# A change to a kernel

A Trainium2 kernel in Tile. Each change is traced through the code before it is run; then its result is given, and at the end why.

## The inputs

From the reference program:

~~~python
D_MODEL = 1024
BATCH = 1
SEQ = 512
DEPTH = 2
GRID_W = 64
CTX_LEN = 256
N_BRANCH = 4
D_BR = D_MODEL // 2
NORM_EPS = 1e-6
RWKV_HEADS = 8
RWKV_HEAD = D_BR // RWKV_HEADS
RWKV_DECAY_LORA = 64
RWKV_AAA_LORA = 64
RWKV_GN_EPS = 64e-5
SSD_HEADS = 8
SSD_HEADDIM = D_BR // SSD_HEADS
SSD_STATE = 128
SSD_GROUPS = 2
SSD_CONV = 3
SSD_CHUNK = 128
SSD_CONV_DIM = D_BR + 2 * SSD_GROUPS * SSD_STATE
HY_ORDER = 2
HY_SHORT = 3
HY_FILTER_WIDTH = 64
HY_BANDS = 16
HY_EMB = 1 + 2 * HY_BANDS
HY_TARGET = 1e-2
HY_FAST_DECAY = 0.3
HY_SLOW_DECAY = 1.5
HY_SHIFT = 0.05
RET_HEADS = 8
RET_HEAD = D_BR // RET_HEADS
RET_CHUNK = 128
RET_GN_EPS = 1e-5
ROPE_BASE = 10000.0
IN_SPLITS = (3 * D_BR, 2 * RWKV_DECAY_LORA, 2 * RWKV_AAA_LORA, D_BR,
             SSD_CONV_DIM, 2 * SSD_HEADS, D_BR,
             (HY_ORDER + 1) * D_BR, D_BR,
             3 * D_BR, D_BR)
N_IN = sum(IN_SPLITS)
kernel_name = 'hybrid_rwkv7_ssd_hyena_retention_dit'
~~~

The reference program's inputs, by name, type and shape:

~~~text
x: float32 [1, 512, 1024]
c: float32 [1, 1024]
ctx: float32 [1, 256, 1024]
c_ctx: float32 [1024]
norm_w: float32 [2, 1024]
ada_w: float32 [2, 1024, 3072]
ada_b: float32 [2, 3072]
in_w: float32 [2, 1024, 7952]
rwkv_mu: float32 [2, 3, 512]
rwkv_w0: float32 [2, 2, 512]
rwkv_w2: float32 [2, 2, 64, 512]
rwkv_a0: float32 [2, 2, 512]
rwkv_a2: float32 [2, 2, 64, 512]
rwkv_k_k: float32 [2, 512]
rwkv_k_a: float32 [2, 512]
rwkv_r_k: float32 [2, 8, 64]
rwkv_gn_w: float32 [2, 512]
rwkv_gn_b: float32 [2, 512]
ssd_conv_w: float32 [2, 1024, 3]
ssd_conv_b: float32 [2, 1024]
ssd_dt_bias: float32 [2, 2, 8]
ssd_a_log: float32 [2, 2, 8]
ssd_d: float32 [2, 8]
ssd_norm_w: float32 [2, 512]
hy_conv_w: float32 [2, 1536, 3]
hy_conv_b: float32 [2, 1536]
hy_w1: float32 [2, 33, 64]
hy_b1: float32 [2, 64]
hy_w2: float32 [2, 64, 64]
hy_b2: float32 [2, 64]
hy_w3: float32 [2, 64, 1024]
hy_freq: float32 [2, 64]
hy_bias: float32 [2, 2, 512]
ret_log_decay: float32 [2, 2, 8]
ret_gn_w: float32 [2, 512]
ret_gn_b: float32 [2, 512]
merge_w: float32 [2, 1024, 4096]
merge_b: float32 [2, 4096]
branch_w: float32 [2, 4, 512, 1024]
out_w: float32 [2, 1024, 1024]
final_norm_w: float32 [1024]
~~~

## The kernel

This version passes the check below. Parts that the changes do not touch are left out, as marked.

~~~python
import math
import numpy as np
import concourse.bass as bass
from concourse import mybir
F32 = mybir.dt.float32
F32R = mybir.dt.float32r
BF16 = mybir.dt.bfloat16
AF = mybir.ActivationFunctionType
ALU = mybir.AluOpType
PSUM = bass.MemoryType.PSUM
DRAM = bass.MemoryType.DRAM
NOSYNC = mybir.DependencyInfo(mybir.DependencyClass.NoSync, mybir.DependencyReason.DATA)
D = 1024
T_LAT, T_CTX, T = 512, 256, 768
CDEC = math.exp(-0.5)
IN_TILES = [c * 128 for c in range(26)] + [3344 + c * 128 for c in range(36)]
TI = dict(r=0, k=4, v=8, zw=12, za=13, ga=14, x=18, B=22, C=24, zs=26, hy=30, gh=42, rq=46, rk=50, rv=54, gr=58)
COLS = {}
NCOLS = 0
# ... lines 20 to 22 left out
    COLS[_n] = (NCOLS, _w)
# ... lines 24 to 27 left out
def consts():
# ... lines 29 to 60 left out
    for nm, n in (("l", T_LAT), ("c", T_CTX)):
        N, nf, hj = 3 * n // 2, 3 * n // 4, n // 2
        kp = 128 if n == 512 else 96
        th = 2 * np.pi * (np.arange(nf) + 0.5) / N
        a = (np.arange(hj) + 0.5)[:, None] * th[None, :]
        c["F" + nm] = np.stack([np.cos(a), np.sin(a)], axis=1).reshape(hj // 128, 128, 2, nf).transpose(1, 2, 0, 3).astype(np.float32)
        b = th[:, None] * np.arange(hj + 1)[None, :]
        g = (2.0 / N) * np.stack([np.cos(b), np.sin(b)], axis=1)
        c["G" + nm] = g.reshape(nf // kp, kp, 2, hj + 1).transpose(1, 2, 0, 3).astype(np.float32)
        j = np.arange(hj)
        tix = np.concatenate([hj + j, hj - 1 - j])
        jf = tix.astype(np.float32)
# ... lines 73 to 79 stand in the diff
    f = {k: np.asarray(v) for k, v in inp.items()}
    a = {}
    w = f["in_w"].reshape(L, 8, 128, 7952).transpose(0, 2, 1, 3)
    a["in_w"] = np.stack([w[..., c:c + 128] for c in IN_TILES], axis=1)
    a["dt_w"] = w[..., 3328:3344]
# ... lines 85 to 91 stand in the diff
    cols = []
    for l in range(L):
        p = dict(norm_w=colmat(f["norm_w"][l]), mu=colmat(f["rwkv_mu"][l]), w0=colmat(f["rwkv_w0"][l]), a0=colmat(f["rwkv_a0"][l]),
                 k_k=colmat(f["rwkv_k_k"][l]), k_a=colmat(f["rwkv_k_a"][l]), r_k=colmat(f["rwkv_r_k"][l]),
                 rgw=colmat(f["rwkv_gn_w"][l]), rgb=colmat(f["rwkv_gn_b"][l]),
                 scw=f["ssd_conv_w"][l].reshape(8, 128, 3).transpose(1, 0, 2).reshape(128, 24), scb=colmat(f["ssd_conv_b"][l]),
                 sd=colmat(np.repeat(f["ssd_d"][l], 64)), snw=colmat(f["ssd_norm_w"][l]),
                 hcw=f["hy_conv_w"][l].reshape(12, 128, 3).transpose(1, 0, 2).reshape(128, 36), hcb=colmat(f["hy_conv_b"][l]),
# ... lines 100 to 104 left out
                 adab=colmat(f["ada_b"][l]), hyv=np.tile(np.stack([f["hy_b1"][l], f["hy_b2"][l], f["hy_freq"][l]], axis=-1), (2, 1)))
        cols.append(np.concatenate([p[n] for n in COLS], axis=1))
# ... lines 107 to 119 left out
class K:
# ... lines 121 to 123 left out
        self.V, self.S, self.G, self.P = nc.vector, nc.scalar, nc.gpsimd, nc.tensor
    def tile(self, pool, shape, dt=F32, tag=None, bufs=None):
        self.n += 1
        kw = {}
        bufs = bufs or self.BUFS.get(tag)
        if bufs is not None:
# ... lines 130 to 139 stand in the diff
        return Ps(self.pst(tag, shape))
    def mm(self, ps, out, lhsT, rhs, tr=False):
        p0, n = out.start_partition(), out.partition_size()
        q = set(range(p0 // 32, (p0 + n - 1) // 32 + 1))
        start = not (q & ps.started)
        assert start or q <= ps.started
        ps.started |= q
        i = self.P.matmul(out, lhsT, rhs, start=start, stop=True, skip_group_check=True, is_transpose=tr or None)
        if ps.last is not None:
            self.tc.add_manual_dep(i.ins, ps.last, NOSYNC, reason="bank order")
        ps.last = i.ins.name
        return i
    def transpose(self, ps, out, in_):
        return self.mm(ps, out, in_, self.ident[: in_.partition_size(), : in_.partition_size()], tr=True)
    def split(self, hi, lo, src, scale=None, heng=None, leng=None):
        if scale is None:
            (heng or self.S).copy(out=hi, in_=src) if heng is None else heng.tensor_copy(out=hi, in_=src)
            (leng or self.V).tensor_tensor(out=lo, in0=src, in1=hi.bitcast(F32), op=ALU.subtract)
        else:
            self.S.activation(out=hi, in_=src, func=AF.Copy, scale=scale)
            self.V.scalar_tensor_tensor(out=lo, in0=src, scalar=scale, in1=hi.bitcast(F32), op0=ALU.mult, op1=ALU.subtract)
    def weights(self, src, K, N):
        raw = self.tile(self.wpool, [128, K, N], F32, "wraw512")
        self.nc.sync.dma_start(out=raw[:], in_=src)
        hi = self.tile(self.wpool, [128, K, N], F32R, "whi512")
        lo = self.tile(self.wpool, [128, K, N], F32R, "wlo512")
        self.split(hi[:], lo[:], raw[:])
        return hi, lo
    def dense(self, srcs, uh, ul, segs, M=128):
        out = {t0: self.pst("dl" if n > 256 else "dc", [128, n]) for t0, n in segs}
        nk = len(srcs) * 4
        for j, src in enumerate(srcs):
# ... lines 172 to 179 left out
        src = self.a["in_w"][l, ti]
# ... lines 181 to 190 left out
        self.ones = self.tile(c, [128, 128], F32, "ones")
# ... lines 192 to 194 left out
    def load_stream(self, c):
        self.xps = []
        for i in range(2):
            t = self.tile(c, [128, T + 4], F32, f"xp{i}")
            self.G.memset(t[:, 0:1], 0.0)
            self.G.memset(t[:, 513:515], 0.0)
            self.G.memset(t[:, 771:772], 0.0)
            self.xps.append(t)
        self.nxp = 0
    def load_rwkv(self, c):
        self.maska = self.tile(c, [128, 2, 128], F32, "maska")
        self.nc.sync.dma_start(out=self.maska[:], in_=self.a["maska"])
        self.reset = self.tile(c, [128, T], BF16, "reset")
        self.V.memset(self.reset[:], 1.0)
        self.V.memset(self.reset[:].rearrange("p (c t) -> p c t", t=64)[:, :, 0:1], 0.0)
# ... lines 210 to 215 left out
        for t0, n in segs:
# ... lines 217 to 223 left out
        self.S.activation(out=y, in_=x, func=AF.Abs_reciprocal_sqrt)
        self.V.tensor_tensor(out=t, in0=y, in1=y, op=ALU.mult)
        self.V.scalar_tensor_tensor(out=t, in0=x, scalar=-0.5, in1=t, op0=ALU.mult, op1=ALU.mult)
        self.V.scalar_tensor_tensor(out=y, in0=t, scalar=1.5, in1=y, op0=ALU.add, op1=ALU.mult)
        return y_
    def cond(self):
        self.cs = self.tile(self.cpool, [128, 8, 2], F32, "cs")
        th = self.tile(self.cpool, [128, 8, 2], F32, "cth")
        self.nc.sync.dma_start(out=self.cs[:], in_=self.a["cond"])
        self.S.activation(out=th[:], in_=self.cs[:], func=AF.Tanh, scale=0.5)
        self.V.scalar_tensor_tensor(out=self.cs[:], in0=th[:], scalar=1.0, in1=self.cs[:], op0=ALU.add, op1=ALU.mult)
# ... lines 235 to 262 stand in the diff
        self.V.scalar_tensor_tensor(out=self.scalec[:], in0=self.modc[l][:, 8:16, :], scalar=1.0,
                                    in1=self.col("norm_w", 0, 8).unsqueeze(2).to_broadcast([128, 8, 2]), op0=ALU.add, op1=ALU.mult)
    def layer_cols(self, l):
        self.cols = self.cols2[l]
        self.dc = self.tile(self.lpool, [128, 64], F32, "dcols")
        self.mbh = self.tile(self.lpool, [128, 32], F32, "mbh")
        V = self.V
        V.tensor_scalar(out=self.dc[:, 0:12], in0=self.col("mu", 0, 12), scalar1=-1.0, scalar2=1.0, op0=ALU.mult, op1=ALU.add)
        V.tensor_scalar(out=self.dc[:, 12:24], in0=self.col("mu", 0, 12), scalar1=0.5, scalar2=None, op0=ALU.mult)
        V.tensor_scalar(out=self.dc[:, 24:40], in0=self.col("w0", 0, 16), scalar1=0.5, scalar2=None, op0=ALU.mult)
        V.tensor_scalar(out=self.dc[:, 44:48], in0=self.col("sd", 0, 4), scalar1=0.5, scalar2=None, op0=ALU.mult)
        V.tensor_scalar(out=self.mbh[:], in0=self.col("mb", 0, 32), scalar1=0.5, scalar2=None, op0=ALU.mult)
        V.tensor_scalar(out=self.dc[:, 40:44], in0=self.col("k_a", 0, 4), scalar1=-1.0, scalar2=2.0, op0=ALU.mult, op1=ALU.add)
    def norm_u(self, l, i, ht, p):
        s = 0 if i < 4 else 1
        sq = self.tile(p, [128, D], F32, "hsq")
        ss = self.tile(p, [128, 2], F32, "hss")
        self.S.activation(out=sq[:], in_=ht[:], func=AF.Square, accum_out=ss[:, 0:1])
        self.G.tensor_scalar(out=ss[:, 0:1], in0=ss[:, 0:1], scalar1=1.0 / D, scalar2=1e-6, op0=ALU.mult, op1=ALU.add)
        self.G.tensor_tensor(out=ss[:, 1:2], in0=ss[:, 0:1], in1=self.mhalf[:, 0:1], op=ALU.pow)
        self.V.tensor_scalar(out=sq[:], in0=ht[:], scalar1=ss[:, 1:2], scalar2=None, op0=ALU.mult)
        for h in range(2):
            ps = self.ps("cc", [128, 4, 128])
            for k in range(4):
                self.transpose(ps, ps.t[:, k, :], sq[:, (4 * h + k) * 128:(4 * h + k + 1) * 128])
            uf = self.tile(p, [128, 4, 128], F32, "uf")
            for k in range(4):
                kk = 4 * h + k
                self.S.activation(out=uf[:, k, :], in_=ps.t[:, k, :], func=AF.Identity, scale=self.scalec[:, kk, s:s + 1], bias=self.shiftc[:, kk, s:s + 1])
            hi = self.uh[:, 4 * h:4 * h + 4, i * 128:(i + 1) * 128]
            self.S.copy(out=hi, in_=uf[:])
            self.V.tensor_tensor(out=self.ul[:, 4 * h:4 * h + 4, i * 128:(i + 1) * 128], in0=uf[:], in1=hi.bitcast(F32), op=ALU.subtract)
    def headsum(self, rhs, segs):
        out = {}
        for t0, n in segs:
# ... lines 298 to 301 left out
        V, S = self.V, self.S
        q = self.tile(pool, [128, T], F32, tag)
        a, b = segs[0][0], segs[-1][0] + segs[-1][1]
        for t0, nn in segs:
            S.activation(out=q[:, t0:t0 + nn], in_=ps[t0][:, :nn], func=AF.Square)
        m = self.headsum(q, segs)
        for t0, nn in segs:
            V.tensor_scalar(out=q[:, t0:t0 + nn], in0=m[t0][:, :nn], scalar1=1.0 / 64, scalar2=eps, op0=ALU.mult, op1=ALU.add)
        r = self.newton_rsqrt(pool, tag, q[:, a:b], [128, T], n=b - a)
        for t0, nn in segs:
            V.tensor_tensor(out=y[:, t0:t0 + nn], in0=ps[t0][:, :nn], in1=r[:, t0 - a:t0 - a + nn], op=ALU.mult)
    def apply_gate(self, g, y, no):
        self.V.scalar_tensor_tensor(out=y[:, :no], in0=g[:, :no], scalar=0.5, in1=y[:, :no], op0=ALU.mult, op1=ALU.mult)
    def stream(self, l, need_ctx, items):
        V, S, G = self.V, self.S, self.G
        both = [(0, 512), (512, 256)]
        osegs = both if need_ctx else both[:1]
# ... lines 319 to 324 stand in the diff
                src = self.a["merge_w"][l, j]
            elif nm == "dt":
                src = self.a["dt_w"][l]
            else:
                src = self.a["in_w"][l, TI[nm] + j]
            M = 16 if nm == "dt" else 128
            ps = self.dense([src[:, 0:4], src[:, 4:8]], self.uh, self.ul, sg, M)
# ... lines 332 to 351 left out
            elif nm in ("x", "B", "C"):
# ... lines 353 to 355 left out
                S.activation(out=t[:, :n1], in_=g[:, :n1], func=AF.Tanh, scale=0.5)
                V.scalar_tensor_tensor(out=g[:, :n1], in0=t[:, :n1], scalar=1.0, in1=g[:, :n1], op0=ALU.add, op1=ALU.mult)
            else:
                for t0, n in sg:
                    S.activation(out=g[:M, t0:t0 + n], in_=ps[t0][:M], func=AF.Copy, scale=0.125 if nm == "rq" else 1.0)
            self.nc.sync.dma_start(out=self.pd[nm][l][j, :, :n1] if nm != "dt" else self.pd[nm][l], in_=g[:M, :n1])
    def fetch(self, l, nm, j, n, pool, tag):
# ... lines 363 to 394 stand in the diff
        S.activation(out=sq[:], in_=k[:], func=AF.Square, scale=self.col("k_k", ct))
        ss = self.headsum(sq, segs)
        x = et()
        for t0, n in segs:
            V.tensor_scalar(out=x[:, t0:t0 + n], in0=ss[t0][:, :n], scalar1=1e-12, scalar2=None, op0=ALU.max)
        y = self.newton_rsqrt(p, "et", x[:], [128, T], T)
        kk = self.tile(p, [128, T], F32, "kk")
        V.scalar_tensor_tensor(out=kk[:], in0=k[:], scalar=self.col("k_k", ct), in1=y[:], op0=ALU.mult, op1=ALU.mult)
        A = self.tile(p, [128, 48, 128], F32, "A")
        ar, kbt, vt = [], [], []
        pc = self.tile(p, [128, 12, 2], F32, "pc")
        ksum = None
        for d in range(2):
            rows = slice(64 * d, 64 * d + 64)
            def lo(z, w, func_bias):
                o = et()
                for t0, n in segs:
                    ps = self.pst("d1", [128, 512])
# ... lines 413 to 419 stand in the diff
            V.tensor_tensor_scan(out=Lc[:], data0=self.reset[:], data1=src, initial=0.0, op0=ALU.mult, op1=ALU.add)
            Pp = self.tile(p, [128, 12, 65], F32, "Pp")
            G.memset(Pp[:, :, 0:1], 1.0)
# ... lines 423 to 429 stand in the diff
            V.scalar_tensor_tensor(out=ta[:], in0=ta[:], scalar=1.0, in1=kk[:], op0=ALU.add, op1=ALU.mult)
            def rv(tile):
# ... lines 432 to 436 left out
            AR = self.tile(p, [128, 12, 2, 64], F32, "AR", bufs=3)
# ... lines 438 to 464 left out
                        ps = self.ps("cc", [128, 4, 128])
# ... lines 466 to 471 left out
            kt = self.tile(p, [128, 12, 128], F32, "KBt", bufs=2)
            for g in range(3):
                ps = self.ps("cc", [128, 4, 128])
# ... lines 475 to 482 left out
            vd = self.tile(p, [128, 6, 128], F32, "vt", bufs=2)
            for g in range(2):
                ps = self.ps("cc", [128, 3, 128])
# ... lines 486 to 493 left out
        V.scalar_tensor_tensor(out=ksum[:, :no], in0=ksum[:, :no], scalar=self.col("r_k", ct), in1=r[:, :no], op0=ALU.mult, op1=ALU.mult)
        cb = self.headsum(ksum, osegs)
        for t0, n in osegs:
# ... lines 497 to 499 left out
        B = kb[:, 0:1024].rearrange("p (t s) -> p t s", s=32)
# ... lines 501 to 524 left out
            X = self.tile(p, [128, 24, 32], F32, "et")
            for d in range(2):
                ps = self.ps("cc", [128, 12, 32])
# ... lines 528 to 532 left out
                ps = self.ps("cc", [128, 12, 32])
# ... lines 534 to 537 left out
        Y = {t0: self.ps("yl" if n > 256 else "yc", [128, n]) for t0, n in osegs}
        Z = None
# ... lines 540 to 543 left out
            UV = self.tile(p, [128, 2, 2, 64], F32, "UV")
# ... lines 545 to 547 left out
            pcm = self.tile(p, [128, 2, 128], F32, "pcm")
            G.tensor_tensor(out=pcm[:], in0=self.bones[:].unsqueeze(1).to_broadcast([128, 2, 128]), in1=pc[:, c, :].unsqueeze(2).to_broadcast([128, 2, 128]), op=ALU.mult)
            Rp = self.ps("cc", [128, 4, 64])
# ... lines 551 to 557 left out
            Rs = self.tile(p, [128, 4, 64], F32, "Rs")
            S.copy(out=Rs[hb], in_=Rp.t[hb])
            Up = self.ps("cc", [128, 4, 64])
# ... lines 561 to 566 left out
                Zp = self.ps("cc", [128, 2, 128])
                for d in range(2):
                    self.mm(Zp, Zp.t[:, d, :], kbt[d][:, slot[d], :], UV[:, d].rearrange("p h x -> p (h x)"))
                Zn = self.tile(p, [128, 2, 128], F32, "Z")
# ... lines 571 to 590 left out
        S.activation(out=y[:, :no], in_=y[:, :no], func=AF.Identity, scale=self.col("rgw", ct), bias=self.col("rgb", ct))
        V.tensor_tensor(out=y[:, :no], in0=y[:, :no], in1=bonus[:, :no], op=ALU.add)
        return y, no
    def conv3(self, xp, segs, out, w0, w1, w2, b):
        for t0, n in segs:
# ... lines 596 to 600 left out
        tc, V, S, G = self.tc, self.V, self.S, self.G
        segs = [(0, 512), (512, 256)]
        osegs = segs if need_ctx else segs[:1]
        no = T if need_ctx else 512
# ... lines 605 to 617 left out
        V.tensor_tensor(out=xr[:], in0=tp.t[:], in1=b6(self.col("dtb", 0, 16)), op=ALU.add)
        V.scalar_tensor_tensor(out=e[:], in0=xr[:], scalar=-1.0, in1=xr[:], op0=ALU.mult, op1=ALU.max)
        S.activation(out=e[:], in_=e[:], func=AF.Exp, scale=-1.0)
        V.tensor_scalar(out=z[:], in0=e[:], scalar1=2.0, scalar2=None, op0=ALU.add)
        V.reciprocal(out=z[:], in_=z[:])
        V.tensor_tensor(out=z[:], in0=z[:], in1=e[:], op=ALU.mult)
        V.tensor_tensor(out=z2[:], in0=z[:], in1=z[:], op=ALU.mult)
        V.tensor_scalar(out=q[:], in0=z2[:], scalar1=1.0 / 17, scalar2=None, op0=ALU.mult)
        for k in (15, 13, 11, 9, 7, 5, 3):
            V.scalar_tensor_tensor(out=q[:], in0=q[:], scalar=1.0 / k, in1=z2[:], op0=ALU.add, op1=ALU.mult)
        V.scalar_tensor_tensor(out=q[:], in0=q[:], scalar=1.0, in1=z[:], op0=ALU.add, op1=ALU.mult)
        V.tensor_scalar(out=xr[:], in0=xr[:], scalar1=0.0, scalar2=None, op0=ALU.max)
        dt = sm("dt")
        V.scalar_tensor_tensor(out=dt[:], in0=q[:], scalar=2.0, in1=xr[:], op0=ALU.mult, op1=ALU.add)
        adt = sm("adt")
        av = self.tile(p, [128, 16], F32, "av")
        S.activation(out=av[:], in_=self.col("alog", 0, 16), func=AF.Exp)
        V.scalar_tensor_tensor(out=adt[:], in0=dt[:], scalar=-1.0, in1=b6(av[:]), op0=ALU.mult, op1=ALU.mult)
# ... lines 636 to 763 left out
    def ret(self, l, need_ctx, p):
        tc, V, S, G = self.tc, self.V, self.S, self.G
        segs = [(0, 512), (512, 256)]
        osegs = segs if need_ctx else segs[:1]
        self.load_smask(p)
        ld = {}
        for n, sh in (("dif", [128, 2, 128]), ("xidx", [128, 2, 128]), ("zidx", [128, 2]), ("rope", [128, 2, 512])):
            ld[n] = self.tile(p, sh, F32, n)
            self.nc.sync.dma_start(out=ld[n][:], in_=self.a[n])
        Dm = self.tile(p, [128, 8, 128], F32, "Dm")
        D2 = self.tile(p, [128, 8, 128], F32, "D2")
        for d, t in ((0, Dm), (1, D2)):
            for h in range(8):
                S.activation(out=t[:, h, :], in_=ld["dif"][:, d, :], func=AF.Exp, scale=self.col("lgr", 8 * d + h))
            G.tensor_tensor(out=t[:], in0=t[:], in1=self.smask[:, d, :].unsqueeze(1).to_broadcast([128, 8, 128]), op=ALU.mult)
        V.tensor_tensor(out=Dm[:], in0=Dm[:], in1=D2[:], op=ALU.add)
        zeta = self.tile(p, [128, 2, 8], F32, "zeta")
        for d in range(2):
            S.activation(out=zeta[:, d, :], in_=self.col("lgr", 8 * d, 8), func=AF.Exp, scale=ld["zidx"][:, d:d + 1])
        gch = self.tile(p, [128, 8], F32, "gch")
        S.activation(out=gch[:], in_=self.col("lg", 0, 8), func=AF.Exp, scale=128.0)
        for ct in range(4):
            self.ret_ct(l, ct, need_ctx, p, segs, osegs, ld, Dm, zeta, gch)
    def ret_ct(self, l, ct, need_ctx, p, segs, osegs, ld, Dm, zeta, gch):
# ... lines 788 to 845 left out
        for t0, n in osegs:
# ... lines 847 to 858 left out
            for b in range(nb):
                c = t0 // 128 + b
                for h in range(2):
                    hr = slice(64 * h, 64 * h + 64)
                    self.mm(Y, Y.t[hr, b * 128:b * 128 + 128], vt[:, c, hr], att[h][:, b, :])
                for d in range(2):
                    if sin[d, c] is not None:
                        self.mm(Y, Y.t[:, b * 128:b * 128 + 128], sin[d, c][:, d, :], qx[d][:, c * 128:c * 128 + 128])
            self.groupnorm({t0: Y.t}, [(t0, n)], 1e-5, p, "rt2", y)
        S.activation(out=y[:, :no], in_=y[:, :no], func=AF.Identity, scale=self.col("tgw", ct), bias=self.col("tgb", ct))
        self.apply_gate(self.fetch(l, "gr", ct, no, p, "rt2"), y, no)
# ... lines 870 to 876 stand in the diff
        c1 = 6.28125
        c2 = float(np.float32(round((2 * math.pi - c1) * 2 ** 20) / 2 ** 20))
        c3 = 2 * math.pi - c1 - c2
        for cst in (c1, c2, c3):
            V.scalar_tensor_tensor(out=x, in0=t, scalar=-cst, in1=x, op0=ALU.mult, op1=ALU.add)
# ... lines 882 to 884 left out
    def hy_consts(self, p, names):
        shapes = dict(Fl=[128, 2, 2, 384], Gl=[128, 2, 3, 257], Fc=[128, 2, 1, 192], Gc=[96, 2, 2, 129])
        cst = {}
        for n in names:
# ... lines 889 to 895 stand in the diff
        w1 = self.tile(p, [33, 64], F32, "w1")
        w2 = self.tile(p, [64, 64], F32, "w2")
# ... lines 898 to 947 stand in the diff
            ps = self.ps(tags[cs], [128, 3, 128])
            for kt in range(nk):
                for jt in range(hj // 128):
                    self.mm(ps, ps.t[:kp, kt, :], cst["F" + nm][:, cs, jt, kt * kp:(kt + 1) * kp], src(cs, jt))
            self.S.copy(out=dst[:kp, cs, :nk], in_=ps.t[:kp, :nk])
    def hyena(self, l, need_ctx, p):
        osegs = [(0, 512), (512, 256)] if need_ctx else [(0, 512)]
        cst = self.hy_consts(p, ("Fl", "Gl", "Fc", "Gc") if need_ctx else ("Fl", "Gl"))
        for ct in range(4):
            self.hy_ct(l, ct, need_ctx, p, osegs, T if need_ctx else 512, cst)
# ... lines 958 to 1009 left out
    def merge(self, l, m, need_ctx, p, acc, first):
        V, S, G = self.V, self.S, self.G
        segs = [(0, 512), (512, 256)] if need_ctx else [(0, 512)]
        no = T if need_ctx else 512
        yh = self.tile(p, [128, 4, T], F32R, "yh")
        yl = self.tile(p, [128, 4, T], F32R, "yl")
        for ct in range(4):
            yr = self.tile(p, [128, T], F32, "yr")
            self.nc.sync.dma_start(out=yr[:, :no], in_=self.yd[m, ct, :, :no])
            self.split(yh[:, ct, :no], yl[:, ct, :no], yr[:, :no])
        for oc in range(8):
            g = self.fetch(l, "mg", m * 8 + oc, no, p, "mg")
            bp = self.dense([self.a["branch_w"][l, m, oc]], yh, yl, segs)
            for t0, n in segs:
                if first:
                    V.scalar_tensor_tensor(out=acc[:, oc, t0:t0 + n], in0=g[:, t0:t0 + n], scalar=1.0, in1=bp[t0][:, :n], op0=ALU.add, op1=ALU.mult)
                else:
                    V.scalar_tensor_tensor(out=g[:, t0:t0 + n], in0=g[:, t0:t0 + n], scalar=1.0, in1=bp[t0][:, :n], op0=ALU.add, op1=ALU.mult)
                    G.tensor_tensor(out=acc[:, oc, t0:t0 + n], in0=acc[:, oc, t0:t0 + n], in1=g[:, t0:t0 + n], op=ALU.add)
    def outp(self, l, need_ctx, acc, ah, al):
# ... lines 1030 to 1032 left out
        with self.tc.tile_pool(name=f"out{l}", bufs=1, reuse_waits="tile") as p:
# ... lines 1034 to 1067 left out
            else:
                fw = self.tile(p, [128, D], F32, "fw")
                nc.sync.dma_start(out=fw[:], in_=self.a["fnw"])
                for i in range(nt):
                    sq = self.tile(p, [128, D], F32, "hsq")
                    ss = self.tile(p, [128, 2], F32, "hss")
                    S.activation(out=sq[:], in_=hn[i][:], func=AF.Square, accum_out=ss[:, 0:1])
                    G.tensor_scalar(out=ss[:, 0:1], in0=ss[:, 0:1], scalar1=1.0 / D, scalar2=1e-6, op0=ALU.mult, op1=ALU.add)
# ... lines 1076 to 1091 stand in the diff
            return tc.tile_pool(name=name, bufs=1, reuse_waits="tile", side=side, **kw)
        with tc.tile_pool(name="const", bufs=1) as self.cpool, tc.tile_pool(name="layer", bufs=1) as self.lpool, \
                tc.tile_pool(name="dram", bufs=1, space=DRAM) as dp:
            self.modd = [self.tile(dp, [16, 128], F32, f"modd{l}") for l in range(2)]
            self.yd = self.tile(dp, [4, 4, 128, T], F32, "yd")
            self.hd = self.tile(dp, [6, 128, D], F32, "hd")
            self.hfd = [self.tile(dp, [4, 2, 2, 128, 2, 3, 128], F32, f"hfd{l}") for l in range(2)]
            self.pd = {n: [self.tile(dp, [c, 128, T] if n != "dt" else [16, T], F32, f"pd{n}{l}") for l in range(2)]
                       for n, c in (("r", 4), ("k", 4), ("v", 4), ("ga", 4), ("hy", 12), ("x", 4), ("B", 2), ("C", 2), ("rq", 4), ("rk", 4), ("rv", 4),
                                    ("gh", 4), ("zs", 4), ("gr", 4), ("mg", 32), ("dt", 1))}
            self.load_consts()
            self.cols2 = [self.tile(self.lpool, [128, NCOLS], F32, f"cols{l}") for l in range(2)]
            self.modc = [self.tile(self.lpool, [128, 24, 2], F32, f"modc{l}") for l in range(2)]
            self.hinv = [None, None]
# ... lines 1106 to 1155 stand in the diff
def kernel(**inputs):
    import concourse.bacc as _bacc
    import concourse.tile as _tile
# ... lines 1159 to 1161 left out
    aps = {n: nc.dram_tensor(n, v.shape, mybir.dt.from_np(v.dtype), kind="ExternalInput").ap() for n, v in arrays.items()}
# ... lines 1163 to 1167 left out
~~~

## The check

Each version is built for the chip and then run in the instruction-level simulator with its race detector on. The run must end, and the outputs must be finite and agree with the reference within bounds. A version can fail by a data race, a semaphore race, a deadlock, NaN or inf, wrong values, a read of memory that it has not written, or a refusal by the build. The simulator fills memory that was never written with NaN and refuses most reads of bytes that still belong to an earlier tile. Tile gives a tile its slot at its first write; tiles of one tag take their slots in the order in which the code first writes them, while other ready work may be reordered; a deadlock over slots is found when the kernel is built.

## Change 1, to the kernel above

~~~diff
--- before.py
+++ after.py
@@ -73,7 +73,7 @@
         ang = (2.0 * math.pi * jf / n)[:, None] * bands
         c["ft" + nm] = np.concatenate([(jf / max(n - 1, 1))[:, None], np.cos(ang), -np.sin(ang)], axis=-1).T.astype(np.float32)
         win = np.exp(-(np.abs(tix - n // 2) / (n / 2.0))[:, None] * deltas[None, :]) + 0.05
-        c["wn" + nm] = win.reshape(n // 128, 128, 4, 128).transpose(2, 1, 0, 3).astype(np.float32)
+        c["wn" + nm] = win.reshape(n // 128, 128, 2, 256).transpose(2, 1, 0, 3).astype(np.float32)
     return c
 def pack(inp):
     L = 2
@@ -85,7 +85,7 @@
     a["merge_w"] = f["merge_w"].reshape(L, 8, 128, 32, 128).transpose(0, 3, 2, 1, 4)
     a["branch_w"] = f["branch_w"].reshape(L, 4, 4, 128, 8, 128).transpose(0, 1, 4, 3, 2, 5)
     a["out_w"] = f["out_w"].reshape(L, 8, 128, 4, 256).transpose(0, 3, 2, 1, 4)
-    a["ada_w"] = f["ada_w"].reshape(L, 8, 128, 6, 512).transpose(0, 3, 2, 1, 4)
+    a["ada_w"] = f["ada_w"].reshape(L, 8, 128, 24, 128).transpose(0, 3, 2, 1, 4)
     a["cond"] = np.stack([f["c"].reshape(8, 128).T, f["c_ctx"].reshape(8, 128).T], axis=-1)
     a["x"] = f["x"].reshape(T_LAT, D)
     a["ctx"] = f["ctx"].reshape(T_CTX, D)
@@ -130,10 +130,10 @@
             kw["bufs"] = bufs
         return pool.tile(shape, dt, tag=tag, name=f"{tag}_{self.n}", **kw)
     BUFS = dict(KB=1, gt=4, stc=10, S=6, att=2, zn=2, yr=1, mg=2, rt2=5, rt=2, st=5, E=3, m2=2, cbm=2, dd=2, xd=2, sd=1, yo=1, ub=2, hw=2, ha=2, heo=1,
-                H=2, Hs=2, eo=1, eot=1, U=2, Yf=1, t1=1, ss=1, et=4, AR=3, KBt=2, vt=2, UV=2, Rs=2, Z=2, pcm=2, wraw512=3, whi512=2, wlo512=2, fg=4, adaw=3,
+                H=2, Hs=1, eo=1, eot=1, U=2, Yf=1, t1=1, ss=1, et=4, AR=3, KBt=2, vt=2, UV=2, Rs=2, Z=2, pcm=2, wraw512=3, whi512=2, wlo512=2, fg=4, adaw=2, fh=3, hx=3, fraw=2, xh=1, xl=1,
                 ht=2, hsq=2, hss=1, uf=2, uc0=1)
-    PSUM_A = (dict(cc=3, yl=1, yc=1, d1=1, dl=1, dc=1), dict(cc=3, yl=1, d1=1, dl=2, dc=1))
-    PSUM_B = (dict(h=3, s=2, sy=1, dl=1, dc=1), dict(h=3, s=2, sy=1, dl=2))
+    PSUM_A = dict(cc=3, yl=1, yc=1, d1=1, dl=1, dc=1)
+    PSUM_B = dict(h=3, s=2, sy=1, dl=1, dc=1)
     def pst(self, tag, shape):
         return self.tile(self.psum, shape, F32, tag, bufs=self.pb[tag])
     def ps(self, tag, shape):
@@ -235,28 +235,27 @@
         self.V.tensor_scalar(out=self.cs[:], in0=self.cs[:], scalar1=0.5, scalar2=None, op0=ALU.mult)
     def ada_lead(self, l, p):
         ps = self.ps("dl", [128, 16, 2])
-        for j in range(4):
-            for h in range(2):
-                w = self.tile(p, [128, 4, 512], F32, "adaw")
-                self.nc.sync.dma_start(out=w[:], in_=self.a["ada_w"][l, j, :, 4 * h:4 * h + 4])
-                for b in range(4):
-                    for k in range(4):
-                        self.mm(ps, ps.t[:, 4 * j + b, :], w[:, k, b * 128:(b + 1) * 128], self.cs[:, 4 * h + k, :])
+        for j in range(0, 16, 2):
+            w = self.tile(p, [128, 2, 8, 128], F32, "adaw")
+            self.nc.sync.dma_start(out=w[:], in_=self.a["ada_w"][l, j:j + 2].rearrange("j p k x -> p j k x"))
+            for b in range(2):
+                for k in range(8):
+                    self.mm(ps, ps.t[:, j + b, :], w[:, b, k, :], self.cs[:, k, :])
         self.V.tensor_tensor(out=self.modc[l][:, 0:16, :], in0=ps.t[:], in1=self.col("adab", 0, 16).unsqueeze(2).to_broadcast([128, 16, 2]), op=ALU.add)
-    def ada_fill(self, l, j0):
-        for j in range(j0, 24):
-            ps = self.ps("dc", [128, 2])
-            for h in range(2):
-                w = self.tile(self.wpool, [128, 4, 128], F32, "wraw512")
-                self.nc.sync.dma_start(out=w[:], in_=self.a["ada_w"][l, j // 4, :, 4 * h:4 * h + 4, (j % 4) * 128:(j % 4) * 128 + 128])
-                for k in range(4):
-                    self.mm(ps, ps.t[:], w[:, k, :], self.cs[:, 4 * h + k, :])
-            self.V.tensor_scalar(out=self.modc[l][:, j, :], in0=ps.t[:], scalar1=self.cols2[l][:, COLS["adab"][0] + j:COLS["adab"][0] + j + 1], scalar2=None, op0=ALU.add)
-        ps = self.ps("dc", [16, 128])
-        self.transpose(ps, ps.t[:], self.modc[l][:, 16:24, :].rearrange("p c s -> p (c s)"))
-        t = self.tile(self.lpool, [16, 128], F32, "gt16")
-        self.V.tensor_copy(out=t[:], in_=ps.t[:])
-        self.nc.sync.dma_start(out=self.modd[l], in_=t[:])
+    def ada_block(self, l, j):
+        ps = self.ps("dc", [128, 2])
+        for h in range(2):
+            w = self.tile(self.wpool, [128, 4, 128], F32, "wraw512")
+            self.nc.sync.dma_start(out=w[:], in_=self.a["ada_w"][l, j, :, 4 * h:4 * h + 4])
+            for k in range(4):
+                self.mm(ps, ps.t[:], w[:, k, :], self.cs[:, 4 * h + k, :])
+        self.V.tensor_scalar(out=self.modc[l][:, j, :], in0=ps.t[:], scalar1=self.cols2[l][:, COLS["adab"][0] + j:COLS["adab"][0] + j + 1], scalar2=None, op0=ALU.add)
+        if j == 23:
+            ps = self.ps("dc", [16, 128])
+            self.transpose(ps, ps.t[:], self.modc[l][:, 16:24, :].rearrange("p c s -> p (c s)"))
+            t = self.tile(self.lpool, [16, 128], F32, "gt16")
+            self.V.tensor_copy(out=t[:], in_=ps.t[:])
+            self.nc.sync.dma_start(out=self.modd[l], in_=t[:])
     def mod_cols(self, l):
         self.shiftc = self.modc[l][:, 0:8, :]
         self.scalec = self.tile(self.lpool, [128, 8, 2], F32, f"scalec{l}")
@@ -319,6 +318,9 @@
         def fg():
             return self.tile(self.fpool, [128, T], F32, "fg")
         for nm, j in items:
+            if nm == "ada":
+                self.ada_block(*j)
+                continue
             sg = osegs if nm in ("r", "hy", "C", "rq", "ga", "gh", "zs", "gr", "mg") else both
             n1 = sg[-1][0] + sg[-1][1]
             if nm == "mg":
@@ -363,32 +365,33 @@
         t = self.tile(pool, [128, T], F32, tag)
         self.nc.sync.dma_start(out=t[:, :n], in_=self.pd[nm][l][j, :, :n])
         return t
-    def rwkv(self, l, need_ctx, p, items):
-        S = self.S
+    def rwkv(self, l, need_ctx, pa, pb, items):
         segs = [(0, 512), (512, 256)]
         osegs = segs if need_ctx else segs[:1]
-        self.load_rwkv(p)
-        zw = self.tile(p, [128, T], F32, "zw")
-        za = self.tile(p, [128, T], F32, "za")
-        for nm, z in (("zw", zw), ("za", za)):
+        self.load_rwkv(pb)
+        for ct in range(4):
+            y, no = self.rwkv_ct(l, ct, need_ctx, pa, pb, segs, osegs)
+            self.stream(l, need_ctx, items[ct])
+            self.apply_gate(self.fetch(l, "ga", ct, no, pb, "et"), y, no)
+            self.nc.sync.dma_start(out=self.yd[0, ct, :, :no], in_=y[:, :no])
+    def rwkv_lead(self, l, need_ctx, p):
+        self.zw = self.tile(p, [128, T], F32, "zw")
+        self.za = self.tile(p, [128, T], F32, "za")
+        for nm, z in (("zw", self.zw), ("za", self.za)):
             src = self.a["in_w"][l, TI[nm]]
+            segs = [(0, 512), (512, 256)]
             ps = self.dense([src[:, 0:4], src[:, 4:8]], self.uh, self.ul, segs)
             for t0, n in segs:
-                S.activation(out=z[:, t0:t0 + n], in_=ps[t0][:], func=AF.Tanh if nm == "zw" else AF.Copy)
-        self.stream(l, need_ctx, items[0])
-        for ct in range(4):
-            y, no = self.rwkv_ct(l, ct, need_ctx, p, zw, za, segs, osegs)
-            self.stream(l, need_ctx, items[ct + 1])
-            self.apply_gate(self.fetch(l, "ga", ct, no, p, "et"), y, no)
-            self.nc.sync.dma_start(out=self.yd[0, ct, :, :no], in_=y[:, :no])
-    def rwkv_ct(self, l, ct, need_ctx, p, zw, za, segs, osegs):
+                self.S.activation(out=z[:, t0:t0 + n], in_=ps[t0][:], func=AF.Tanh if nm == "zw" else AF.Copy)
+        self.stream(l, need_ctx, [(n, 0) for n in "krv"])
+    def rwkv_ct(self, l, ct, need_ctx, pa, p, segs, osegs):
         V, S, G = self.V, self.S, self.G
         lora = self.tile(p, [128, 2, 128], F32, "lora")
         self.nc.sync.dma_start(out=lora[:], in_=self.a["lora"][l, ct])
         no = T if need_ctx else 512
-        r = self.fetch(l, "r", ct, no, p, "r")
-        k = self.fetch(l, "k", ct, T, p, "k")
-        v = self.fetch(l, "v", ct, T, p, "v")
+        r = self.fetch(l, "r", ct, no, pa, "r")
+        k = self.fetch(l, "k", ct, T, pa, "k")
+        v = self.fetch(l, "v", ct, T, pa, "v")
         def et():
             return self.tile(p, [128, T], F32, "et")
         sq = et()
@@ -413,7 +416,7 @@
                     self.P.matmul(ps[:, :n], lora[rows, w, :], z[rows, t0:t0 + n], start=True, stop=True)
                     S.activation(out=o[:, t0:t0 + n], in_=ps[:, :n], func=AF.Tanh, scale=0.5, bias=func_bias)
                 return o
-            th = lo(zw, 0, self.dc[:, 24 + 4 * d + ct:25 + 4 * d + ct])
+            th = lo(self.zw, 0, self.dc[:, 24 + 4 * d + ct:25 + 4 * d + ct])
             G.tensor_scalar(out=th[:], in0=th[:], scalar1=1.0, scalar2=None, op0=ALU.add)
             Lc = et()
             src = th[:, ::-1] if d else th[:]
@@ -423,7 +426,7 @@
             S.activation(out=Pp[:, :, 1:65], in_=Lc[:].rearrange("p (c t) -> p c t", t=64), func=AF.Exp, scale=-0.5 * CDEC)
             Pi = et()
             S.activation(out=Pi[:], in_=Lc[:], func=AF.Exp, scale=0.5 * CDEC)
-            ta = lo(za, 1, self.dc[:, 32 + 4 * d + ct:33 + 4 * d + ct])
+            ta = lo(self.za, 1, self.dc[:, 32 + 4 * d + ct:33 + 4 * d + ct])
             kd = et() if d else self.tile(p, [128, T], F32, "kd0")
             V.tensor_scalar(out=kd[:], in0=ta[:], scalar1=self.col("k_a", ct), scalar2=self.dc[:, 40 + ct:41 + ct], op0=ALU.mult, op1=ALU.add)
             V.tensor_tensor(out=kd[:], in0=kd[:], in1=k[:], op=ALU.mult)
@@ -870,7 +873,7 @@
         self.nc.sync.dma_start(out=self.yd[3, ct, :, :no], in_=y[:, :no])
     def sin_(self, x, n, p):
         V = self.V
-        t = self.tile(p, [64, T], F32, "sn")
+        t = self.tile(p, [64, T], F32, "fh")
         x, t = x[:64, :n], t[:, :n]
         V.tensor_scalar(out=t, in0=x, scalar1=1.0 / (2 * math.pi), scalar2=12582912.0, op0=ALU.mult, op1=ALU.add)
         V.tensor_scalar(out=t, in0=t, scalar1=-12582912.0, scalar2=None, op0=ALU.add)
@@ -889,7 +892,7 @@
             cst[n] = self.tile(p, shapes[n], F32, n)
             self.nc.sync.dma_start(out=cst[n][:], in_=self.a[n])
         return cst
-    def hy_filters(self, l, need_ctx, p, cst):
+    def hy_filters(self, l, need_ctx, p):
         V, S, G = self.V, self.S, self.G
         osegs = [(0, 512), (512, 256)] if need_ctx else [(0, 512)]
         no = T if need_ctx else 512
@@ -898,50 +901,74 @@
         w3 = self.tile(p, [64, 1024], F32, "w3")
         self.nc.sync.dma_start(out=w1[:], in_=self.a["hw1"][l])
         self.nc.sync.dma_start(out=w2[:], in_=self.a["hw2"][l])
+        ft = self.tile(p, [64, T], F32, "fh")
+        self.nc.sync.dma_start(out=ft[:33, 0:512], in_=self.a["ftl"])
+        if need_ctx:
+            self.nc.sync.dma_start(out=ft[:33, 512:768], in_=self.a["ftc"])
         self.nc.sync.dma_start(out=w3[:], in_=self.a["hw3"][l])
-        ft = self.tile(p, [33, T], F32, "ft")
-        self.nc.sync.dma_start(out=ft[:, 0:512], in_=self.a["ftl"])
-        if need_ctx:
-            self.nc.sync.dma_start(out=ft[:, 512:768], in_=self.a["ftc"])
-        h1 = self.tile(p, [64, T], F32, "h1")
-        h2 = self.tile(p, [64, T], F32, "h2")
         o_ = COLS["hyv"][0]
         hv = self.cols2[l][:, o_:o_ + 3]
-        for src, w, dst, b in ((ft, w1, h1, 0), (h1, w2, h2, 1)):
+        src = ft[:33]
+        for w, b in ((w1, 0), (w2, 1)):
+            dst = self.tile(p, [64, T], F32, "fh")
             for t0, n in osegs:
                 ps = self.pst("yl", [128, 512])
                 self.P.matmul(ps[:64, :n], w[:], src[:, t0:t0 + n], start=True, stop=True)
                 V.tensor_scalar(out=dst[:, t0:t0 + n], in0=ps[:64, :n], scalar1=hv[:64, b:b + 1], scalar2=hv[:64, 2:3], op0=ALU.add, op1=ALU.mult)
             self.sin_(dst, no, p)
+            src = dst[:]
         self.hinv[l] = self.tile(self.lpool, [128, 4, 2, 2], F32, f"hinv{l}")
-        for ct in range(4):
-            win = self.tile(p, [128, 6, 128], F32, "win")
-            self.nc.sync.dma_start(out=win[:, 0:4, :], in_=self.a["wnl"][ct])
-            if need_ctx:
-                self.nc.sync.dma_start(out=win[:, 4:6, :], in_=self.a["wnc"][ct])
-            for o in range(2):
-                for si, (t0, n) in enumerate(osegs):
-                    nm = "lc"[si]
-                    nj, w0 = n // 128, 4 * si
-                    njh = nj // 2
-                    fp = self.ps("yl", [128, 4, 128])
-                    for jt in range(nj):
-                        self.mm(fp, fp.t[:, jt, :], h2[:, t0 + jt * 128:t0 + (jt + 1) * 128], w3[:, o * 512 + ct * 128:o * 512 + (ct + 1) * 128])
-                    hw = self.tile(p, [128, 4, 128], F32, "hw")
-                    V.tensor_tensor(out=hw[:, :nj], in0=fp.t[:, :nj], in1=win[:, w0:w0 + nj], op=ALU.mult)
-                    ha = self.tile(p, [128, 4, 128], F32, "ha")
-                    S.activation(out=ha[:, :nj], in_=hw[:, :nj], func=AF.Abs)
-                    np_ = self.ps("yl", [128, 1])
-                    for jt in range(nj):
-                        self.mm(np_, np_.t[:], ha[:, jt, :], self.ones[:, 0:1])
-                    V.reciprocal(out=self.hinv[l][:, ct, o, si:si + 1], in_=np_.t[:])
-                    heo = self.tile(p, [128, 2, 2, 128], F32, "heo")
+        for si, (t0, n) in enumerate(osegs):
+            nm = "lc"[si]
+            nj = n // 128
+            njh = nj // 2
+            nf = 3 * n // 4
+            kp, nk = (128, 3) if nm == "l" else (96, 2)
+            fsh = [128, 2, njh, nf]
+            fh = self.tile(p, fsh, F32R, "F" + nm + "h")
+            fl = self.tile(p, fsh, F32R, "F" + nm + "l")
+            for cs in range(2):
+                for jt in range(njh):
+                    raw = self.tile(p, [128, 384], F32, "fraw")
+                    self.nc.sync.dma_start(out=raw[:, :nf], in_=self.a["F" + nm][:, cs, jt])
+                    self.split(fh[:, cs, jt], fl[:, cs, jt], raw[:, :nf])
+            for hf in range(2):
+                win = self.tile(p, [128, 4, 256], F32, "win")
+                self.nc.sync.dma_start(out=win[:, :nj], in_=self.a["wn" + nm][hf])
+                for o in range(2):
+                    hw = self.tile(p, [128, 4, 256], F32, "hx")
+                    for jp in range(njh):
+                        fp = self.ps("yl", [128, 2, 256])
+                        for q in range(2):
+                            jt = 2 * jp + q
+                            c0 = o * 512 + hf * 256
+                            self.mm(fp, fp.t[:, q, :], src[:, t0 + jt * 128:t0 + (jt + 1) * 128], w3[:, c0:c0 + 256])
+                        V.tensor_tensor(out=hw[:, 2 * jp:2 * jp + 2], in0=fp.t[:], in1=win[:, 2 * jp:2 * jp + 2], op=ALU.mult)
+                    heo = self.tile(p, [128, 2, 2, 256], F32, "hx")
                     G.tensor_tensor(out=heo[:, 0, :njh], in0=hw[:, 0:njh], in1=hw[:, njh:nj], op=ALU.add)
-                    G.tensor_tensor(out=heo[:, 1, :njh], in0=hw[:, 0:njh], in1=hw[:, njh:nj], op=ALU.subtract)
-                    H = self.tile(p, [128, 2, 3, 128], F32, "Hs")
-                    self.hy_dft(lambda cs, jt: heo[:, cs, jt, :], cst, nm, n // 2, H, ("yc", "d1"))
-                    kp, nk = (128, 3) if nm == "l" else (96, 2)
-                    self.nc.sync.dma_start(out=self.hfd[l][ct, o, si, :kp, :, :nk], in_=H[:kp, :, :nk])
+                    V.tensor_tensor(out=heo[:, 1, :njh], in0=hw[:, 0:njh], in1=hw[:, njh:nj], op=ALU.subtract)
+                    S.activation(out=hw[:, :nj], in_=hw[:, :nj], func=AF.Abs)
+                    np_ = self.ps("yl", [128, 2])
+                    for c in range(2):
+                        for jt in range(nj):
+                            self.mm(np_, np_.t[:, c:c + 1], hw[:, jt, c * 128:(c + 1) * 128], self.ones[:, 0:1])
+                    V.reciprocal(out=self.hinv[l][:, 2 * hf:2 * hf + 2, o, si], in_=np_.t[:])
+                    xh = self.tile(p, [128, 2, 2, 256], F32R, "xh")
+                    xl = self.tile(p, [128, 2, 2, 256], F32R, "xl")
+                    self.split(xh[:, :, :njh], xl[:, :, :njh], heo[:, :, :njh])
+                    H = self.tile(p, [128, 2, 2, 3, 128], F32, "Hs")
+                    for cs in range(2):
+                        for k0, k1 in ((0, 2), (2, nk)):
+                            if k0 == k1:
+                                continue
+                            ps = self.ps("yc" if (cs + k0 // 2) % 2 else "d1", [128, 2, 256])
+                            for kt in range(k0, k1):
+                                for jt in range(njh):
+                                    for f_, x_ in ((fh, xh), (fh, xl), (fl, xh)):
+                                        self.mm(ps, ps.t[:kp, kt - k0, :], f_[:, cs, jt, kt * kp:(kt + 1) * kp], x_[:, cs, jt, :])
+                            S.copy(out=H[:kp, :, cs, k0:k1], in_=ps.t[:kp, :k1 - k0].rearrange("p k (c x) -> p c k x", c=2))
+                    for c in range(2):
+                        self.nc.sync.dma_start(out=self.hfd[l][2 * hf + c, o, si, :kp, :, :nk], in_=H[:kp, c, :, :nk])
     def hy_dft(self, src, cst, nm, hj, dst, tags):
         kp, nk = (128, 3) if nm == "l" else (96, 2)
         for cs in range(2):
@@ -1076,16 +1103,15 @@
                     G.tensor_tensor(out=ss[:, 1:2], in0=ss[:, 0:1], in1=self.mhalf[:, 0:1], op=ALU.pow)
                     V.scalar_tensor_tensor(out=sq[:], in0=hn[i][:], scalar=ss[:, 1:2], in1=fw[:], op0=ALU.mult, op1=ALU.mult)
                     nc.sync.dma_start(out=self.out[i * 128:(i + 1) * 128], in_=sq[:])
-    def next_u(self, l):
-        with self.tc.tile_pool(name="hin", bufs=2, reuse_waits="tile") as p:
-            for i in range(6):
-                ht = self.tile(p, [128, D], F32, "ht")
-                if l == 0:
-                    src = self.a["x"][i * 128:(i + 1) * 128] if i < 4 else self.a["ctx"][(i - 4) * 128:(i - 3) * 128]
-                else:
-                    src = self.hd[i]
-                self.nc.sync.dma_start(out=ht[:], in_=src)
-                self.norm_u(l, i, ht, p)
+    def next_u(self, l, p):
+        for i in range(6):
+            ht = self.tile(p, [128, D], F32, "ht")
+            if l == 0:
+                src = self.a["x"][i * 128:(i + 1) * 128] if i < 4 else self.a["ctx"][(i - 4) * 128:(i - 3) * 128]
+            else:
+                src = self.hd[i]
+            self.nc.sync.dma_start(out=ht[:], in_=src)
+            self.norm_u(l, i, ht, p)
     def run(self):
         tc = self.tc
         def pool(name, side="left", **kw):
@@ -1106,50 +1132,59 @@
             for l in range(2):
                 self.nc.sync.dma_start(out=self.cols2[l][:], in_=self.a["cols"][l])
             self.cond()
-            rest = [("dt", 0)] + [(n, j) for n, c in (("hy", 12), ("x", 4), ("B", 2), ("C", 2), ("rq", 4), ("rk", 4), ("rv", 4), ("gh", 4), ("zs", 4), ("gr", 4), ("mg", 32)) for j in range(c)]
-            items = [[(n, 0) for n in "krv"]] + [[(n, c + 1) for n in "krv"] + [("ga", c)] for c in range(3)] + [[("ga", 3)]]
+            items = [[(n, c + 1) for n in "krv"] + [("ga", c)] for c in range(3)] + [[("ga", 3)]]
+            def some(**kw):
+                return [(n, j) for n, c in kw.items() for j in range(c)]
+            rest1 = [("hy", 4 * j + c) for c in range(4) for j in range(3)] + some(gh=4, dt=1, x=4, B=2, C=2, zs=4)
+            rest2 = some(rq=4, rk=4, rv=4, gr=4, mg=32)
+            adas = [("ada", (0, j)) for j in range(16, 24)] + [("ada", (1, j)) for j in range(24)]
             for l in range(2):
                 need = l == 0
+                if need:
+                    r1 = [x for i, it in enumerate(rest1) for x in ([it, adas[i]] if i < len(adas) else [it])]
+                    r2 = [x for i, it in enumerate(rest2) for x in ([it, adas[len(rest1) + i]] if len(rest1) + i < len(adas) else [it])]
+                else:
+                    r1, r2 = rest1, rest2
                 self.layer_cols(l)
                 with pool(f"w{l}") as self.wpool:
-                    self.pb = self.PSUM_A[l]
-                    with pool(f"u{l}", "right") as up, pool(f"fill{l}") as self.fpool, pool(f"psA{l}", space=PSUM) as self.psum:
-                        self.load_stream(self.fpool)
-                        self.uh = self.tile(up, [128, 8, T], F32R, "uh")
-                        self.ul = self.tile(up, [128, 8, T], F32R, "ul")
-                        if l == 0:
-                            with pool("ada") as p:
-                                self.ada_lead(0, p)
-                        self.mod_cols(l)
-                        self.next_u(l)
-                        if l == 0:
-                            with pool("filt") as p:
-                                cst = self.hy_consts(p, ("Fl", "Fc"))
-                                for ll in range(2):
-                                    self.hy_filters(ll, ll == 0, p, cst)
-                        self.hs = "d1"
-                        with pool(f"rw{l}") as p:
-                            self.rwkv(l, need, p, items)
-                        self.stream(l, need, rest)
-                        if l == 0:
-                            self.ada_fill(0, 16)
-                            self.ada_fill(1, 0)
-                    self.pb = self.PSUM_B[l]
-                    with pool(f"acc{l}") as ap:
-                        acc = self.tile(ap, [128, 8, T], F32, "acc")
+                    with pool(f"u{l}", "right") as up, pool(f"fill{l}") as self.fpool:
+                        self.pb = self.PSUM_A
+                        with pool(f"psA{l}", space=PSUM) as self.psum:
+                            self.hs = "d1"
+                            self.load_stream(self.fpool)
+                            self.uh = self.tile(up, [128, 8, T], F32R, "uh")
+                            self.ul = self.tile(up, [128, 8, T], F32R, "ul")
+                            with pool(f"ra{l}") as pa:
+                                with pool(f"filt{l}") as p, pool(f"hin{l}") as hp:
+                                    if l == 0:
+                                        with pool("ada") as p2:
+                                            self.ada_lead(0, p2)
+                                    self.mod_cols(l)
+                                    self.next_u(l, hp)
+                                    self.hy_filters(l, need, p)
+                                self.rwkv_lead(l, need, pa)
+                                with pool(f"rw{l}") as p:
+                                    self.rwkv(l, need, pa, p, items)
+                            self.stream(l, need, r1)
+                        self.pb = self.PSUM_B
                         with pool(f"psB{l}", space=PSUM) as self.psum:
                             self.hs = "s"
-                            with pool(f"mg{l}") as mp:
-                                with pool(f"hy{l}", "right") as p:
-                                    self.hyena(l, need, p)
-                                    with pool(f"ssd{l}", "right") as p2:
-                                        self.ssd(l, need, p2)
-                                    with pool(f"ret{l}", "right") as p2:
-                                        self.ret(l, need, p2)
-                                for i, m in enumerate((0, 2, 1, 3)):
-                                    self.merge(l, m, need, mp, acc, i == 0)
-                        self.pb = dict(dl=4)
-                        with pool(f"aa{l}") as aa, pool(f"psC{l}", space=PSUM) as self.psum:
+                            with pool(f"hy{l}") as p:
+                                self.hyena(l, need, p)
+                            with pool(f"ssd{l}") as p:
+                                self.ssd(l, need, p)
+                            n2 = r2.index(("mg", 0))
+                            self.stream(l, need, r2[:n2])
+                            with pool(f"ret{l}") as p:
+                                self.ret(l, need, p)
+                            self.stream(l, need, r2[n2:])
+                    self.pb = dict(dl=4, dc=3)
+                    with pool(f"psC{l}", space=PSUM) as self.psum, pool(f"acc{l}", "right") as ap:
+                        acc = self.tile(ap, [128, 8, T], F32, "acc")
+                        with pool(f"mg{l}", "right") as mp:
+                            for i, m in enumerate((0, 2, 1, 3)):
+                                self.merge(l, m, need, mp, acc, i == 0)
+                        with pool(f"aa{l}", "right") as aa:
                             ah = self.tile(aa, [128, 8, T], F32R, "ah")
                             al = self.tile(aa, [128, 8, T], F32R, "al")
                             self.outp(l, need, acc, ah, al)
~~~

### Trace

1. Hunks in order.
 - `wnl`/`wnc` become two blocks of 256 columns; `ada_w` becomes 24 blocks of 128.
 - `BUFS`: `Hs` 2→1, `adaw` 3→2, new `fh`, `hx`, `fraw`, `xh`, `xl`. `PSUM_A`/`PSUM_B` are now one dict each for both layers.
 - `ada_lead` loads `[128,2,8,128]`; `ada_fill` becomes `ada_block`, called from `stream`.
 - `rwkv` splits into `rwkv_lead` and `rwkv`; `zw`, `za`, `r`, `k`, `v` move to pool `pa`.
 - `hy_filters` is rewritten with F32R hi/lo tables and 256-wide blocks, and runs once per layer.
 - `next_u` takes a pool. `run` reorders pools and streams; `merge` moves into the last PSUM pool.

2. Ada layout. `reshape(L, 8, 128, 24, 128).transpose(0, 3, 2, 1, 4)` gives [L,24,128,8,128]. The source `[l, j:j + 2].rearrange("j p k x -> p j k x")` is [128,2,8,128], the tile's shape. Row k*128+p pairs with `self.cs[:, k, :]`, since `cond` is `reshape(8, 128).T`. At j=0 blocks 0 and 1 are written, at j=6 blocks 6 and 7, at j=14 blocks 14 and 15: sixteen in all. `ada_block` reads `[l, j, :, 4 * h:4 * h + 4]`, [128,4,128], which fits.

3. Do the 16 groups in one `dl` bank damage each other? Only the first `mm` has `start=True`. Block 0 ends before block 1 begins, and block 1's columns have clear bits, so its first product overwrites and the rest add. That is the Trainium skill's PSUM idiom of `first_mm` only on the first matmul in the bank, with disjoint columns. Closed.

4. Does every ada block run before its reader? `adas` has 8+24=32 entries. `rest1` has 12+4+1+4+2+2+4=29, so `r1` carries (0,16)…(0,23) and (1,0)…(1,20). `rest2` has 16+32=48; its indices 0, 1, 2 take `adas[29..31]` = (1,21), (1,22), (1,23). Each layer's j=23 comes last in its layer, so the transpose of `modc[l][:, 16:24, :]` sees all eight blocks. `modd[0]` is written in `r1`, before `outp(0)`. `mod_cols(1)` comes after both streams of layer 0. `mod_cols(0)` reads only 0:16, from `ada_lead`. Closed.

5. Streams against fetches. `rwkv_lead` streams k, r, v for 0. `items[0..2]` give k, r, v for 1..3 and ga 0..2; `items[3]` gives ga 3. Each `stream(items[ct])` precedes the `ga` fetch of that ct. `rest1` gives hy, gh, dt, x, B, C and zs before `hyena` and `ssd`. `r2[:n2]` holds rq, rk, rv and gr (16) with three ada entries, before `ret`; all 32 mg are streamed before `merge`. The bodies of `hy_ct` and of most of `ssd` are left out, but the item names cover every `pd` entry.

6. PSUM tags. `PSUM_A`: 3+1+1+1+1+1=8 banks. `PSUM_B`: 3+2+1+1+1=8. Last pool: 4+3=7. `hy_filters` uses yl, yc and d1, and layer 1 now has yc. `dense` uses dl and dc, present in all three dicts. `ada_block` uses dc, present in A and B. Closed for the printed users; `outp` formerly had only dl=4 and still has it.

7. Filter MLP. `fh` has 3 slots: ft, h1, sin scratch, h2, sin scratch. h2 takes ft's slot, whose last readers are the w1 matmuls, already issued and independent of h2. The second scratch needs h1 or the first scratch released; h1's readers are the w2 matmuls, which precede it. Can it block? No, no release waits on the tile that takes its slot. Rows 0:33 of ft are written and only `ft[:33]` is read; the columns are 0:512, plus 512:768 when `need_ctx`, matching `osegs`.

8. Window and block product. For l, nj=4 and njh=2: jp=0 fills rows 0,1 of `hw`, jp=1 rows 2,3. For c, nj=2 and njh=1: one trip. `fp` is 2*256*4=2048 B, one bank; q=0 starts it, q=1 overwrites on clear bits. The window `[hf]` is [128,nj,256], columns hf*256 on, as in `c0 = o * 512 + hf * 256`. Channel blocks 2hf and 2hf+1 line up with `hfd[l][2 * hf + c, ...]`.

9. In-place Abs: does it overtake the even/odd sums? `G.tensor_tensor` and `V.tensor_tensor` read `hw` before `S.activation(out=hw...)` in code order, and Tile orders write after read by access history. `np_` then sums |hw| over jt per c; c=1's first product lands on a clear column. `[128,2]` matches `hinv[:, 2hf:2hf+2, o, si]`. VectorE has one PSUM input here. Closed.

10. The `hx` ring: hw, heo, hw, heo over 3 slots. The fourth tile takes the second slot, and heo0's readers are the two split instructions, which depend on nothing later. The single slots of `xh`, `xl` and `Hs` release after the DFT matmuls and the two output DMAs, all earlier in the order. Whether `hy_ct` also uses tag `Hs` stands in left-out lines, so nothing is rested on it.

11. DFT. For l: (0,2) fills two kt columns of a 2 KiB bank, (2,3) one. For c: kp=96, nk=2, and (2,2) is skipped. Quadrants {0,1,2} repeat identically in one bank, so the assert in `mm` holds. Each kt sums njh*3 products, the first overwriting. `f_[:, cs, jt, kt*kp:...]` is [128,kp] and `x_[:, cs, jt, :]` is [128,256], both F32R, as in `dense`. The omitted term is lo×lo, small. The copy out is [kp,2,k,128] on both sides; `H[:kp, c, :, :nk]` is [kp,2,nk,128], the shape of the `hfd` slice.

12. Reads of unwritten bytes? `split(xh[:, :, :njh]...)` covers what the matmuls read; for c only index 0 is used. `raw[:, :nf]` equals its DMA range. `H[:kp, :, cs, 0:nk]` is complete before its DMAs. None found.

13. Space at the widest new point, layer 0 with filt, hin and ada open. filt: w1/w2/w3 4608, fh 9216, Fl pair 12288, Fc pair 3072, fraw 3072, win 4096, hx 12288, xh/xl 8192, Hs 6144 = 62976 B. hin about 20500, ada 16384, ra 15360, fill about 18464, w 14336, u 49152. The sum is about 197170 B against about 212992 usable. Constants and layer tiles, partly left out, have about 15 KiB; the printed ones look well below that. The phase-B pools lose acc, mg and the hy+ssd nesting, so they pay for u and fill.

14. Pool nesting. Left side: w, fill, ra, filt, hin, ada; then rw after filt closes. Right side: u, then acc, mg, then aa. Each closes in reverse order. `self.fpool` and `self.uh` stay open through the last `stream` in psB; `wpool` stays open for `merge` and `outp`. Names `self.zw` and `self.za` are set in `rwkv_lead` before `rwkv_ct` reads them.

15. Weighing. No printed line yields a fault. The riskiest new access is the shared-bank F32R accumulation in `hy_filters`, closed by `start = not (q & ps.started)` with disjoint columns. What remains open is the unseen const total and tag use in left-out lines. The forecast is a pass.

Verdict before the run: it passes the check (chance of passing: 85 in 100).

### Result

The version passed the check.

## Why change 1 passed

A near version produced NaN or inf:

~~~text
NonfiniteError: pdrq0_23_85 has 98304 nan elements, 100%
~~~

From that version to this one:

~~~diff
--- before.py
+++ after.py
@@ -1174,7 +1174,9 @@
                             with pool(f"ssd{l}") as p:
                                 self.ssd(l, need, p)
+                            n2 = r2.index(("mg", 0))
+                            self.stream(l, need, r2[:n2])
                             with pool(f"ret{l}") as p:
                                 self.ret(l, need, p)
-                            self.stream(l, need, r2)
+                            self.stream(l, need, r2[n2:])
                     self.pb = dict(dl=4, dc=3)
                     with pool(f"psC{l}", space=PSUM) as self.psum, pool(f"acc{l}", "right") as ap:
~~~

The place most easily broken is the order between writing the projection buffers in DRAM and fetching them. `stream` writes `self.pd[nm][l][j, :, :n1]`; `fetch` reads the same bytes. Tile builds its ordering from accesses in the order the code writes them, so a fetch placed before its stream has no earlier write to wait for.

The change splits streaming into `rest1` and `rest2`, and `rest2` holds `rq=4, rk=4, rv=4, gr=4, mg=32`. The passing version calls `self.stream(l, need, r2[:n2])` before `self.ret(l, need, p)`. `n2` is the index of `("mg", 0)`, so all sixteen rq, rk, rv and gr blocks are written first. The mg blocks follow in `r2[n2:]`, still ahead of `merge`.

The near version streamed all of `r2` after `ret`. Its message names `pdrq0`, the layer 0 rq buffer, with 98304 elements, all NaN. That is 128 * 768, one `[128, T]` block, read before any write. The rq fetch inside `ret_ct` is not printed, so the reading line is likely; the `"gr"` fetch is printed and had the same fault.

The deciding rule, writer before reader in code order, comes from the code and the Tile description; the message confirms it.

On a chip. No chip run of this version is shown, and a pass in the simulator leaves that open.

The trace in hindsight. The forecast was right. Step 5 decided it: `r2[:n2]` holds rq, rk, rv and gr "before `ret`", the order whose loss gave the NaN.

Step 10 is too sure: "The fourth tile takes the second slot". With three `hx` slots, it can also take the first, held by the first `hw`, whose last readers are the `np_` matmuls. These also come earlier, so it closes.

Step 13 guessed the const total. Its "widest new point" was not shown: the rw pool's size rests partly on left-out tiles. The pass settles space and the `Hs` tag doubt of step 10. Step 15 ranked the F32R accumulation riskiest, not the stream order; no run shows that accumulation failing.

To carry over. When a change splits or moves the code that fills DRAM buffers, list each consumer's fetches by name and check that the call writing each of them stands earlier in the code.
